# A change to a kernel

A Trainium2 kernel in raw Bass. Each change is traced through the code before it is run; then its result is given, and at the end why.

## The inputs

From the reference program:

~~~python
D_MODEL = 1024
BATCH = 1
SEQ = 1024
DEPTH = 1
EPS = 1e-6
RWKV_HEADS = 8
RWKV_HEAD_DIM = 64
D_RWKV = RWKV_HEADS * RWKV_HEAD_DIM
DECAY_LORA = 64
AAA_LORA = 64
GATE_LORA = 128
LN_X_EPS = 64e-5
MLA_HEADS = 8
QK_NOPE_DIM = 64
QK_ROPE_DIM = 32
QK_HEAD_DIM = QK_NOPE_DIM + QK_ROPE_DIM
V_HEAD_DIM = 64
D_MLA = MLA_HEADS * V_HEAD_DIM
Q_LORA = 256
KV_LORA = 128
ROPE_THETA = 10000.0
Q_BLOCK = 128
RWKV_COLS = 3 * D_RWKV + DECAY_LORA + AAA_LORA + GATE_LORA
MLA_COLS = Q_LORA + KV_LORA + QK_ROPE_DIM
N_BRANCHES = 2
D_IN = RWKV_COLS + MLA_COLS + N_BRANCHES * D_MODEL
D_BRANCH = 512
N_GROUPS = 4
EXPERTS_PER_GROUP = 8
N_EXPERTS = N_GROUPS * EXPERTS_PER_GROUP
TOP_K = 2
D_EXPERT = 256
kernel_name = "hybrid_rwkv7_mla_hmoe_adaln_block"
~~~

The reference program's inputs, by name, type and shape:

~~~text
x: float32 [1, 1024, 1024]
c: float32 [1, 1024]
positions: int32 [1, 1024]
w_ada: float32 [1, 1024, 6144]
b_ada: float32 [1, 6144]
g_norm_mix: float32 [1, 1024]
w_in: float32 [1, 1024, 4256]
mu_shift: float32 [1, 1792]
w0: float32 [1, 512]
w_decay_up: float32 [1, 64, 512]
a0: float32 [1, 512]
w_a_up: float32 [1, 64, 512]
w_g_up: float32 [1, 128, 512]
k_k: float32 [1, 512]
k_a: float32 [1, 512]
r_k: float32 [1, 8, 64]
ln_x_w: float32 [1, 512]
ln_x_b: float32 [1, 512]
g_q_a: float32 [1, 256]
w_uq: float32 [1, 256, 768]
g_kv_a: float32 [1, 128]
w_ukv: float32 [1, 128, 1024]
q_norm: float32 [1, 96]
k_norm: float32 [1, 96]
w_branch: float32 [1, 2, 512, 1024]
w_out: float32 [1, 1024, 1024]
g_norm_ffn: float32 [1, 1024]
w_router_group: float32 [1, 1024, 4]
b_router_group: float32 [1, 4]
w_router_expert: float32 [1, 1024, 32]
b_router_expert: float32 [1, 32]
w_e_gate: float32 [1, 32, 1024, 256]
w_e_up: float32 [1, 32, 1024, 256]
w_e_down: float32 [1, 32, 256, 1024]
~~~

## The kernel

This version passes the check below. Parts that the changes do not touch are left out, as marked.

~~~python
import math
from contextlib import ExitStack, contextmanager
import numpy as np
import concourse.bass as bass
from concourse import mybir
P = 128
D = 1024
SEQ = 1024
KD = D // P
NT = SEQ // P
EPS = 1e-6
HEADS = 8
N = 64
D_RWKV = HEADS * N
CT = D_RWKV // P
# ... lines 16 to 20 left out
QKD = 96
# ... lines 22 to 27 left out
CHUNK = 64
# ... lines 29 to 36 left out
AX = mybir.AxisListType
# ... lines 38 to 98 left out
    for _ in range(3):
# ... lines 100 to 111 left out
def build(nc, x, c, w_ada, b_ada, g_norm_mix, g_norm_ffn, w_decay_up, w_a_up, w_g_up, g_q_a, w_uq, g_kv_a,
# ... lines 113 to 123 left out
    with ctx:
        def sb(st, name, shape, dt=f32):
            return st.enter_context(nc.sbuf_tensor(name, shape, dt))
# ... lines 127 to 137 left out
        def sems(st, *names):
            return [sem(st, n) for n in names]
# ... lines 140 to 147 left out
                    def _(pool):
                        for s_ in taken:
                            pool.sem_clear(s_)
                taken.clear()
        ps = ctx.enter_context(nc.psum_tensor("ps", [P, 8, 512], f32))
# ... lines 153 to 158 left out
        YTM = sb(ctx, "YTM", [P, CT, SEQ])
# ... lines 160 to 169 left out
        def C(name):
            a, b = CONST[name]
            return cst[:, a:b]
# ... lines 173 to 178 left out
        class Rows:
            def __init__(self, st, col, bank):
# ... lines 181 to 184 left out
                self.b_in, self.rep_s, self.mm, self.done, self.out = sems(
# ... lines 186 to 194 left out
            def replicate(self, eng):
                eng.tensor_copy(self.crep[:], csig[:].unsqueeze(2).broadcast_to([P, KD, P])).then_inc(self.rep_s, 1)
# ... lines 197 to 216 left out
        with phase() as st:
# ... lines 218 to 222 left out
            const_in, c_in, b_in, c_sig, c_rep, mod_mm, mod_ev, dch = sems(
                st, "const_in", "c_in", "b_in", "c_sig", "c_rep", "mod_mm", "mod_ev", "dch0")
            w_in_s = slots(st, "wada", CH)
            with nc.Block() as block:
                @block.sync
                def _(sp):
                    sp.dma_start(ccol[:], c[0].rearrange("(p k) -> p k", k=KD)).then_inc(c_in, 16)
                    for b in range(CH):
                        sp.dma_start(wbuf[:, b], w_ada_v[:, :, b * 512:(b + 1) * 512]).then_inc(w_in_s[b], 16)
                    for dst, src in ((brow, b_ada[:, 0:2 * D]), (gmix, g_norm_mix)):
                        sp.dma_start(dst[:], src.broadcast_to(list(dst.shape))).then_inc(b_in, 16)
                    sp.dma_start(cst[:], consts).then_inc(const_in, 16)
                    sp.dma_start(pc[:], pcol).then_inc(const_in, 16)
                    sp.wait_ge(const_in, 32)
                @block.scalar
                def _(act):
                    act.wait_ge(c_in, 16)
                    nc.scalar.activation(csig[:], ccol[:], ACT.Sigmoid).then_inc(c_sig, 1)
                @block.vector
                def _(dve):
                    link = Chain(dve, dch)
                    dve.wait_ge(c_sig, 1)
                    link(nc.vector.tensor_tensor(csig[:], csig[:], ccol[:], ALU.mult))
                    nc.vector.tensor_copy(crep[:], csig[:].unsqueeze(2).broadcast_to([P, KD, P])).then_inc(c_rep, 1)
                    dve.wait_ge(b_in, 32)
                    for b in range(CH):
                        dve.wait_ge(mod_mm, b + 1)
                        cols = slice(b * 512, (b + 1) * 512)
                        nc.vector.tensor_tensor(mod[:, cols], ps[:, b], brow[:, cols], ALU.add).then_inc(mod_ev, 1)
                    dve.wait_ge(mod_ev, CH)
                    nc.vector.scalar_tensor_tensor(SC_M, SC_M, 1.0, gmix[:], ALU.add, ALU.mult).then_inc(dch, 1)
                @block.tensor
                def _(pe):
                    pe.wait_ge(c_rep, 1)
                    for b in range(CH):
                        pe.wait_ge(w_in_s[b], 16)
                        for k in range(KD):
                            m = nc.tensor.matmul(ps[:, b], crep[:, k], wbuf[:, b, k],
                                                 start=(k == 0), stop=(k == KD - 1))
                        m.then_inc(mod_mm, 1)
# ... lines 263 to 270 left out
        with phase() as st:
# ... lines 272 to 285 left out
            wm_in, wm_hi, wm_lo, w_hi, w_lo, ssq, root, rstd, h_ready, tr, h_hi, h_lo, z_mm, z_ev, z_done, dif, \
                mla_mm, mla_ev, dch, zm_out, zero = sems(
# ... lines 288 to 291 left out
            with nc.Block() as block:
# ... lines 293 to 320 left out
                def _(act):
# ... lines 322 to 324 left out
                    def mla_out(t):
                        act.wait_ge(mla_mm, t + 1)
                        nc.scalar.activation(zm[:, t], ps[:, 4 + t % 2, 0:MLA_COLS], ACT.Copy).then_inc(mla_ev, 1)
                    for t in range(4):
# ... lines 329 to 331 left out
                        nc.scalar.activation(junk, xt[:, t], ACT.Square, accum_out=ss[:, t:t + 1]).then_inc(ssq, 1)
# ... lines 333 to 360 left out
                    def column_tile(i, b):
                        act.wait_ge(z_mm, 2 * i + (b + 1))
                        nc.scalar.activation(zT[:, bass.ds(2 * i + b, 1), 1:SEQ + 1],
                                             ps[:, 2 * b:2 * b + 2].rearrange("p a n -> p (a n)").unsqueeze(1),
                                             ACT.Copy).then_inc(z_ev, 1)
# ... lines 366 to 372 left out
                def _(dve):
# ... lines 374 to 381 left out
                    for half in range(2):
# ... lines 383 to 387 left out
                        nc.vector.reciprocal(rs[:, cols], rs[:, cols]).then_inc(rstd, 1)
# ... lines 389 to 422 left out
                def _(pe):
# ... lines 424 to 448 left out
                    def column_tile(b):
                        for n in range(2):
                            at = slice(n * 512, (n + 1) * 512)
# ... lines 452 to 472 left out
        with phase() as st:
# ... lines 474 to 478 left out
            up_in, low, up_mm, dec, a_done, kraw, sq_done, ss_mm, nr_ev, dch, kdone, pch = sems(
                st, "up_in", "low", "up_mm", "dec", "a_done", "kraw", "sq_done", "ss_mm", "nr_ev", "dch2",
                "kdone", "pch2")
            with nc.Block() as block:
                @block.sync
                def _(sp):
                    sp.dma_start(wup[0:64], w_decay_up[0]).then_inc(up_in, 16)
                    sp.dma_start(wup[64:128], w_a_up[0]).then_inc(up_in, 16)
                    rows2.load(sp)
                    rows2.store(sp, 1)
                    sp.wait_ge(up_in, 32)
                @block.gpsimd
                def _(pool):
                    rows2.replicate(nc.gpsimd)
                    nc.gpsimd.memset(lw_pad[:, CT * SEQ:], 0.0)
                    for c_ in range(CT):
                        pool.wait_ge(kraw, c_ + 1)
                        if c_ >= 2:
                            pool.wait_ge(ss_mm, c_ - 1)
                        nc.gpsimd.tensor_tensor(sq[:, c_ % 2], kk[:, c_], kk[:, c_], ALU.mult).then_inc(sq_done, 1)
                @block.scalar
                def _(act):
                    nc.scalar.activation(Z(WA)[0:64], Z(WA)[0:64], ACT.Tanh).then_inc(low, 1)
                    nc.scalar.activation(Z(GL), Z(GL), ACT.Sigmoid).then_inc(low, 1)
                    for c_ in range(CT):
                        act.wait_ge(up_mm, 2 * c_ + 1)
                        nc.scalar.activation(lw[:, c_], ps[:, 0:2].rearrange("p a n -> p (a n)"), ACT.Sigmoid,
                                             bias=PC("w0", c_)).then_inc(dec, 1)
                        act.wait_ge(up_mm, 2 * c_ + 2)
                        nc.scalar.activation(aa[:, c_], ps[:, 2:4].rearrange("p a n -> p (a n)"), ACT.Sigmoid,
                                             bias=PC("a0", c_)).then_inc(a_done, 1)
                    for c_ in range(CT):
                        act.wait_ge(ss_mm, c_ + 1)
                        nc.scalar.activation(norm[:, c_], ps[:, 6:8].rearrange("p a n -> p (a n)"), ACT.Sqrt)\
                           .then_inc(nr_ev, 1)
# ... lines 514 to 561 left out
        with phase() as st:
# ... lines 563 to 578 left out
            S = sb(st, "S", [P, 2, CT, N])
# ... lines 580 to 605 left out
            with nc.Block() as block:
                @block.gpsimd
                def _(pool):
# ... lines 609 to 617 left out
                    for j in range(NT):
# ... lines 619 to 628 left out
                        for ch in range(2):
                            end = ex[:, 0, :, (ch + 1) * CHUNK - 1:(ch + 1) * CHUNK]
                            nc.gpsimd.tensor_tensor(dg[:, ch], C("id64").unsqueeze(1).broadcast_to([P, CT, N]),
                                                    end.broadcast_to([P, CT, N]), ALU.mult).then_inc(sm["dg"], 1)
# ... lines 633 to 655 left out
                def _(act):
                    def exponentials():
                        nc.scalar.activation(ex[:, 2:4], ex[:, 2:4], ACT.Exp).then_inc(sm["ex"], 1)
                        nc.scalar.activation(ex[:, 0], cum[:], ACT.Exp).then_inc(sm["ex"], 1)
                        nc.scalar.activation(ex[:, 1], cum[:], ACT.Exp, scale=-1.0).then_inc(sm["ex"], 1)
                    act.wait_ge(sm["pre"], 2)
                    exponentials()
                    for j in range(NT):
# ... lines 664 to 666 left out
                        nc.scalar.activation(tok[:].rearrange("p a c n -> p (a c n)"),
                                             ps[:, 1:4].rearrange("p a n -> p (a n)"), ACT.Copy).then_inc(sm["tok"], 1)
# ... lines 669 to 689 left out
                        for c_ in range(2):
# ... lines 691 to 693 left out
                            nc.scalar.activation(S[:, 1 - c_].rearrange("p c n -> p (c n)"), ps[:, 6 + c_, 0:CT * N],
                                                 ACT.Copy).then_inc(sm["st_ev"], 1)
                @block.vector
                def _(dve):
# ... lines 698 to 715 left out
                    for j in range(NT):
# ... lines 717 to 735 left out
                        for g in range(2):
                            for hp in range(2):
                                wait("pair", 2 * g + hp + 1)
# ... lines 739 to 772 left out
                def _(pe):
                    pe.wait_ge(init, 1 + CT)
                    pe.sem_inc(over, 1)
                    for j in range(NT):
# ... lines 777 to 780 left out
                                m = nc.tensor.transpose(ps[:, bank, c_ * P:(c_ + 1) * P], src[:, c_], C("ident"))
# ... lines 782 to 795 left out
                        for c_ in range(CT):
# ... lines 797 to 799 left out
                            for i, src in enumerate((bd, kd)):
                                for hp in range(2):
                                    half = slice(64 * hp, 64 * hp + 64)
                                    for rows in CHROWS:
                                        at = (c_ % 2) * 4 * CHUNK + i * 2 * CHUNK
# ... lines 805 to 861 left out
                        for h in range(HEADS):
                            c_, half = head(h)
                            at = slice(c_ * N, (c_ + 1) * N)
# ... lines 865 to 870 left out
                        for c_ in range(CT):
                            at = slice(c_ * N, (c_ + 1) * N)
# ... lines 873 to 920 left out
        with phase() as st:
# ... lines 922 to 930 left out
            wg_in, cent, sq_s, var_s, root, yn, tr, gm, aff, fin, y_out, dch = sems(
# ... lines 932 to 934 left out
            with nc.Block() as block:
                @block.sync
                def _(sp):
                    sp.dma_start(wg[:], w_g_up[0]).then_inc(wg_in, 16)
                    sp.dma_start(gffn[:], g_norm_ffn).then_inc(rows4.b_in, 16)
                    rows4.load(sp)
                    sp.wait_ge(fin, 2 * NT)
                    sp.dma_start(yr_dram, yT[:].rearrange("p c s -> p (c s)")).then_inc(y_out, 16)
                    rows4.store(sp, 2)
                    sp.wait_ge(y_out, 16)
                @block.vector
                def _(dve):
                    link = Chain(dve, dch)
                    for t in range(NT):
# ... lines 949 to 954 left out
                        if t:
                            dve.wait_ge(sq_s, t)
                            nc.vector.tensor_reduce(var[:, (t - 1) * HEADS:t * HEADS], by_head(sq[:, (t - 1) % 2]),
                                                    AX.X, ALU.add).then_inc(var_s, 1)
                    dve.wait_ge(sq_s, NT)
                    nc.vector.tensor_reduce(var[:, (NT - 1) * HEADS:], by_head(sq[:, (NT - 1) % 2]),
                                            AX.X, ALU.add).then_inc(var_s, 1)
                    dve.wait_ge(var_s, NT)
                    nc.vector.tensor_scalar(var[:], var[:], 1.0 / N, LN_EPS, ALU.mult, ALU.add).then_inc(var_s, 1)
# ... lines 964 to 987 left out
                def _(pool):
                    rows4.replicate(nc.gpsimd)
                @block.scalar
                def _(act):
# ... lines 992 to 998 left out
                    for t in range(NT):
# ... lines 1000 to 1002 left out
                        for c_ in range(CT):
                            nc.scalar.activation(part[:, t % 2, c_], ps[:, t % 2, c_ * P:(c_ + 1) * P], ACT.Identity,
                                                 scale=PC("ln_w", c_), bias=PC("ln_b", c_)).then_inc(aff, 1)
                @block.tensor
                def _(pe):
# ... lines 1008 to 1010 left out
                    for t in range(NT):
# ... lines 1012 to 1015 left out
                        for c_ in range(CT):
                            m = nc.tensor.transpose(ps[:, t % 2, c_ * P:(c_ + 1) * P], yc[:, t, c_ * P:(c_ + 1) * P],
                                                    C("ident"))
# ... lines 1019 to 1025 left out
        QK, QB = 2 * HEADS, 3
        with ExitStack() as st5:
            qkT = sb(st5, "qkT", [P, QK, SEQ])
            vv = sb(st5, "vv", [P, NT, HEADS, N])
            with phase() as st:
                zm = sb(st, "zm5", [P, NT, MLA_COLS])
                wuq = sb(st, "wuq", [P, 2, HEADS * QKD])
                wukv = sb(st, "wukv", [P, HEADS * P])
                g_lat = sb(st, "g_lat", [P, Q_LORA + KV_LORA])
                g_row = sb(st, "g_row", [P, 2, QKD])
                gain = sb(st, "gain", [P, QK, QKD])
# ... lines 1037 to 1045 left out
                qk = sb(st, "qk", [P, QB, QK, QKD])
                sqk = sb(st, "sqk", [P, QK, QKD])
# ... lines 1048 to 1050 left out
                z_in, z_out, m_in, w_in5, lat, root, dch, ang_s, trig_s, zn_s, trl, trl_ev, up, q_ev, v_ev, k_ev, pe_ev, sq_s, \
                    ssn_s, nroot, nrm, gained, roped, trq, trq_a, trq_d, gain_s = sems(
                        st, "z_in", "z_out", "m_in", "w_in5", "lat", "root5", "dch5", "ang_s", "trig_s", "zn_s", "trl", "trl_ev", "up5",
                        "q_ev", "v_ev", "k_ev", "pe_ev", "sq_s5", "ssn_s", "nroot", "nrm", "gained", "roped", "trq",
                        "trq_a", "trq_d", "gain_s")
                with nc.Block() as block:
                    @block.sync
                    def _(sp):
                        sp.dma_start(zm[:].rearrange("p t n -> p (t n)"), zm_dram).then_inc(m_in, 16)
                        sp.dma_start(posi[:], pos).then_inc(m_in, 16)
                        sp.dma_start(g_row[:].rearrange("p a n -> p (a n)"),
                                     qk_gain.broadcast_to([P, 2 * QKD])).then_inc(m_in, 16)
                        sp.dma_start(g_lat[:, 0:Q_LORA], g_q_a.broadcast_to([P, Q_LORA])).then_inc(m_in, 16)
                        sp.dma_start(g_lat[:, Q_LORA:], g_kv_a.broadcast_to([P, KV_LORA])).then_inc(m_in, 16)
                        sp.dma_start(wuq[:], w_uq[0].rearrange("(k p) n -> p k n", p=P)).then_inc(w_in5, 16)
                        sp.dma_start(wukv[:], w_ukv[0]).then_inc(w_in5, 16)
                        sp.wait_ge(z_in, 1)
                        free = y_dram[SURE * P:].rearrange("(a b p) d -> a p b d", p=P, b=8)
                        for a_ in range(free.shape[0]):
                            sp.dma_start(free[a_], zrow[:].unsqueeze(1).broadcast_to([P, 8, D])).then_inc(z_out, 16)
                        sp.wait_ge(z_out, 16 * free.shape[0])
                    @block.gpsimd
                    def _(pool):
# ... lines 1074 to 1082 stand in the diff
                                pool.wait_ge(trq, 4 * (t - QB + 1))
                            nc.gpsimd.tensor_copy(
                                qk[:, t % QB, HEADS:, N:QKD],
                                zm[:, t, Q_LORA + KV_LORA:].unsqueeze(1).broadcast_to([P, HEADS, ROPE])).then_inc(pe_ev, 1)
                        rope_keys(0)
                        for t in range(NT):
                            if t + 1 < NT:
                                rope_keys(t + 1)
                            pool.wait_ge(nrm, t + 1)
                            nc.gpsimd.tensor_tensor(qk[:, t % QB], qk[:, t % QB], gain[:], ALU.mult)\
                              .then_inc(gained, 1)
                    @block.scalar
                    def _(act):
                        act.wait_ge(m_in, 80)
                        n = 0
                        for t in range(NT):
                            for i, (a, b) in enumerate(((0, Q_LORA), (Q_LORA, Q_LORA + KV_LORA))):
# ... lines 1100 to 1102 left out
                                nc.scalar.activation(junk[:, 0:b - a], zm[:, t, a:b], ACT.Square,
                                                     accum_out=sl[:, i, t:t + 1]).then_inc(lat, 1)
# ... lines 1105 to 1109 left out
                        def latents_out(t):
                            act.wait_ge(trl, t + 1)
                            nc.scalar.activation(znT[:, t % 2].rearrange("p a n -> p (a n)"), ps[:, t % 2, 0:3 * P],
                                                 ACT.Copy).then_inc(trl_ev, 1)
                        def queries_out(t):
# ... lines 1115 to 1117 left out
                            nc.scalar.activation(qk[:, t % QB, 0:HEADS].rearrange("p (a h) n -> p a (h n)", a=2),
                                                 ps[:, 2:4, 0:4 * QKD], ACT.Copy).then_inc(q_ev, 1)
# ... lines 1120 to 1125 left out
                        def values_out(t):
                            kv = ps[:, 4:6].rearrange("p a n -> p (a n)").rearrange("p (h n) -> p h n", n=P)
                            nc.scalar.activation(vv[:, t], kv[:, :, N:P], ACT.Copy).then_inc(v_ev, 1)
# ... lines 1129 to 1136 left out
                        for t in range(NT):
# ... lines 1138 to 1143 left out
                            for g in (0, 2):
                                act.wait_ge(trq, 4 * t + g + 1)
                                nc.scalar.activation(qkT[0:QKD, 4 * g:4 * g + 4, t * P:(t + 1) * P],
                                                     ps[0:QKD, 6 + g % 2].rearrange("p (h n) -> p h n", h=4), ACT.Copy)\
                                   .then_inc(trq_a, 1)
                    @block.vector
                    def _(dve):
# ... lines 1151 to 1155 left out
                        link(nc.vector.tensor_tensor(ang[:], posf[:].unsqueeze(2).broadcast_to([P, NT, 16]),
                                                     C("freq").unsqueeze(1).broadcast_to([P, NT, 16]), ALU.mult))
# ... lines 1158 to 1183 left out
                        def keys_out(t):
# ... lines 1185 to 1188 left out
                            nc.vector.tensor_copy(qk[:, t % QB, HEADS:, 0:N], kv[:, :, 0:N]).then_inc(k_ev, 1)
                        def mean_squares(t):
                            dve.wait_ge(sq_s, t + 1)
                            nc.vector.tensor_reduce(ssn[:, t], sqk[:], AX.X, ALU.add).then_inc(ssn_s, 1)
# ... lines 1193 to 1204 left out
                        for t in range(NT):
                            b = t % QB
                            dve.wait_ge(nroot, t + 1)
                            link(nc.vector.reciprocal(ssn[:, t], ssn[:, t]))
                            nc.vector.tensor_tensor(qk[:, b], qk[:, b],
                                                    ssn[:, t].unsqueeze(2).broadcast_to([P, QK, QKD]), ALU.mult)\
# ... lines 1211 to 1222 left out
                            for i in range(2):
                                tri = trig[:, i, t].unsqueeze(1).broadcast_to([P, QK, 16])
                                for j in range(2):
                                    link(nc.vector.tensor_tensor(rot[:, i, j], qk[:, b, :, N + 16 * j:N + 16 * j + 16],
                                                                 tri, ALU.mult))
                            nc.vector.tensor_tensor(qk[:, b, :, N:N + 16], rot[:, 1, 0], rot[:, 0, 1],
                                                    ALU.subtract).then_inc(roped, 1)
                            nc.vector.tensor_tensor(qk[:, b, :, N + 16:QKD], rot[:, 1, 1], rot[:, 0, 0],
# ... lines 1231 to 1236 left out
                    def _(pe):
                        pe.wait_ge(w_in5, 32)
                        def latent_transposes(t):
# ... lines 1240 to 1242 left out
                            for i in range(3):
                                m = nc.tensor.transpose(ps[:, t % 2, i * P:(i + 1) * P],
                                                        zn[:, t % 2, i * P:(i + 1) * P], C("ident"))
                            m.then_inc(trl, 1)
                        def up_projections(t):
# ... lines 1248 to 1252 left out
                            for i in range(2):
                                for k in range(2):
                                    nc.tensor.matmul(ps[:, 2 + i, 0:4 * QKD], znT[:, t % 2, k],
                                                     wuq[:, k, i * 4 * QKD:(i + 1) * 4 * QKD],
# ... lines 1257 to 1259 left out
                                                     start=True, stop=True)
                            m.then_inc(up, 1)
                        for t in range(2):
                            latent_transposes(t)
                            up_projections(t)
                        for t in range(NT):
                            if t + 2 < NT:
                                latent_transposes(t + 2)
                                up_projections(t + 2)
                            pe.wait_ge(roped, 2 * t + 2)
                            for g in range(4):
                                done = trq_d if g % 2 else trq_a
                                if 2 * t + g // 2:
                                    pe.wait_ge(done, 2 * t + g // 2)
                                for i in range(4):
                                    m = nc.tensor.transpose(ps[0:QKD, 6 + g % 2, i * P:(i + 1) * P],
# ... lines 1276 to 1301 stand in the diff
                                w_ = min(512, i * P - a)
                                nc.tensor.matmul(ps[:, bank + a // 512, 0:w_], q, kT_[:, a:a + w_], start=True, stop=True)
# ... lines 1304 to 1400 stand in the diff
        with phase() as st:
            M = alias("M", [P, 2, KD, SEQ])
            G = sb(st, "G", [P, 2, KD, SEQ])
            hs = alias("hs", [P, 2, KD, SEQ])
            hraw = sb(st, "hraw", [P, 2, KD, SEQ])
            wh = alias("wh7", [P, 2, 1024])
            gt = sb(st, "gt7", [P, 2, 1024])[:, 0]
            wl = alias("wl7", [P, 2, 1024])
            wraw = sb(st, "wraw7", [P, 2, 1024])
            hh, hl = hs[:, 0], hs[:, 1]
            yl, yh = yr[:, 0:CT], yr[:, CT:2 * CT]
            ml, mh = M[:, 0], M[:, 1]
            vh = hs[:, 0, 0:CT]
            wo_l = hs[:, 1]
            PIECE = 2
            def wo_h(k):
                return hs[:, 0, (k + CT) % KD]
            y_in, wo_in, gt_in, x_in7, w_hi, w_lo, h_hi, h_lo, y_hi, y_lo, v_hi, v_lo, g_mm, g_ev, b_mm, mer, m_add, \
                m_hi, m_lo, wo_hi, wo_lo, o_mm, o_ev, o_add = sems(
# ... lines 1420 to 1428 left out
            with nc.Block() as block:
                @block.sync
                def _(sp):
# ... lines 1432 to 1458 left out
                    sp.dma_start(gt, mod_dram[:, 2 * D:3 * D].broadcast_to([P, D])).then_inc(gt_in, 16)
                @block.tensor
                def _(pe):
                    def gate_tile(i, br, first):
# ... lines 1463 to 1465 left out
                        for k in range(KD):
# ... lines 1467 to 1469 left out
                            for n in range(2):
                                at = slice(n * 512, (n + 1) * 512)
                                m = three(ps[:, 4 * br + n], (wh[:, br, cols], wl[:, br, cols]),
                                          (hh[:, k, at], hl[:, k, at]), k, KD)
# ... lines 1474 to 1479 left out
                    def branch_tile(i, b, first):
                        pe.wait_ge(w_lo, 2 * i + (b + 1 + N_GATES))
                        for br, mov in enumerate(((yh, yl), (vh, v_lo7))):
# ... lines 1483 to 1488 left out
                            for n in range(2):
                                at = slice(n * 512, (n + 1) * 512)
# ... lines 1491 to 1501 left out
                    for t in range(NT):
                        if t >= 4:
                            pe.wait_ge(o_ev, t - 3)
                        rows = slice(t * P, (t + 1) * P)
                        for k in range(KD):
# ... lines 1507 to 1509 left out
                            for n in range(2):
                                at = slice(n * 512, (n + 1) * 512)
# ... lines 1512 to 1515 left out
                def _(act):
# ... lines 1517 to 1536 left out
                    for br in range(2):
                        gate(KD - 1, br)
                        if br:
                            high_part(vh, YTM[:]).then_inc(v_hi, 1)
# ... lines 1541 to 1560 left out
                def _(dve):
# ... lines 1562 to 1578 left out
                    low_part(v_lo7[:], YTM[:], vh).then_inc(v_lo, 1)
# ... lines 1580 to 1611 left out
                    for t in range(NT):
# ... lines 1613 to 1616 left out
                        nc.vector.tensor_tensor(tmp, flat(ps[:, 2 * (t % 4):2 * (t % 4) + 2]),
                                                gt, ALU.mult).then_inc(o_ev, 1)
                        dve.wait_ge(o_ev, t + 1)
                        nc.vector.tensor_tensor(x1[:, t], x1[:, t], tmp, ALU.add).then_inc(o_add, 1)
        with phase() as st:
# ... lines 1622 to 1637 left out
            both = sb(st, "both", [P, NT, NE])
# ... lines 1639 to 1645 left out
            mods, ssq, msq, root, h2_s, h2_mid, tr, tr_ev, lmm, lg_s, dch, ge, gx, mm8, z_s, plc, tb_s, x1_out = sems(
# ... lines 1647 to 1650 left out
            with nc.Block() as block:
                @block.sync
                def _(sp):
                    sp.dma_start(scf[:], mod_dram[:, 4 * D:5 * D].broadcast_to([P, D])).then_inc(mods, 16)
                    sp.dma_start(shf[:], mod_dram[:, 3 * D:4 * D].broadcast_to([P, D])).then_inc(mods, 16)
                    sp.dma_start(wr[:], w_router).then_inc(mods, 16)
                    sp.dma_start(br_[:], b_router.broadcast_to([P, NG + NE])).then_inc(mods, 16)
                    sp.dma_start(tok_i[:], tokens).then_inc(mods, 16)
                    sp.dma_start(x1_dram, x1[:].rearrange("p t d -> p (t d)")).then_inc(x1_out, 16)
                    for t in range(NT):
                        sp.wait_ge(h2_s, t + 1)
                        sp.dma_start(h2_v[t], h2[:, t % 3]).then_inc(h2_out[t % 3], 16)
                    sp.wait_ge(x1_out, 16)
                    for b in range(3):
                        sp.wait_ge(h2_out[b], 16 * len(range(b, NT, 3)))
                @block.gpsimd
                def _(pool):
                    nc.gpsimd.memset(zero_i[:], 0).then_inc(z_s, 1)
                    pool.wait_ge(z_s, 1)
                    pool.dma_start(slot_dram.rearrange("(p b) a -> p (b a)", p=P), zero_i[:]).then_inc(scattered, 16)
                    pool.wait_ge(scattered, 16)
                    pool.wait_ge(mods, 80)
                    pool.wait_ge(plc, 2)
                    for i in range(2):
                        for t in range(NT):
                            pool.indirect_dma_start(
                                out=slot_dram, in_=tok_i[:, t:t + 1], in_offset=None,
                                out_offset=bass.IndirectOffsetOnAxis(ap=place[:, i, t:t + 1].bitcast(u32), axis=0),
                            ).then_inc(scattered, 16)
                    pool.wait_ge(scattered, 16 + 2 * NT * 16)
                @block.scalar
                def _(act):
                    for t in range(NT):
                        if t:
                            act.wait_ge(ssq, t)
                        nc.scalar.activation(junk[:], x1[:, t], ACT.Square, accum_out=ss[:, t:t + 1]).then_inc(ssq, 1)
                    act.wait_ge(msq, 1)
                    nc.scalar.activation(ss[:], ss[:], ACT.Sqrt).then_inc(root, 1)
                    for t in range(NT):
                        for g in range(2):
# ... lines 1691 to 1693 left out
                            nc.scalar.activation(h2T[:, t % 2, 4 * g:4 * g + 4].rearrange("p a b -> p (a b)"),
                                                 ps[:, 2 * (t % 2) + g], ACT.Copy).then_inc(tr_ev, 1)
                    act.wait_ge(ge, 1)
                    nc.scalar.activation(g1[:], g1[:], ACT.Exp).then_inc(gx, 1)
                    act.wait_ge(ge, 2)
                    nc.scalar.activation(m1[:, 2], m1[:, 2], ACT.Exp).then_inc(gx, 1)
                @block.vector
                def _(dve):
# ... lines 1702 to 1725 left out
                    def wide(ap, n):
                        return ap.unsqueeze(2).broadcast_to([P, NT, n])
# ... lines 1728 to 1735 left out
                    V.tensor_tensor(g1[:], G, wide(gsum[:], NG), ALU.subtract).then_inc(ge, 1)
# ... lines 1737 to 1786 left out
                def _(pe):
# ... lines 1788 to 1810 left out
                    nc.tensor.matmul(ps[:, 6, 0:NT * NE], C("before"), sel, start=True, stop=True)
                    nc.tensor.matmul(ps[:, 7, 0:NT * NE], C("ones"), sel, start=True, stop=True).then_inc(mm8, 1)
        xst.close()
        with phase() as st:
# ... lines 1815 to 1824 left out
            gt_in, xt_s, xt_ev, gmm, sg_s, hid_mid, hid_s, ht, ht_ev, dmm, y_ev, stored, listed = sems(
# ... lines 1826 to 1835 left out
            with nc.Block() as block:
                @block.sync
                def _(sp):
                    sp.dma_start(gt[:], mod_dram[:, 5 * D:6 * D].broadcast_to([P, D])).then_inc(gt_in, 16)
                    n = steps(sp)
                    with sp.Fori(0, n) as i:
                        for b in range(B):
                            e = sp.value_load(table[0:1, bass.ds(B * i + b, 1)], min_val=0, max_val=NE - 1)
                            one = lambda v: v[bass.ds(e, 1)].rearrange("a p k n -> (a p) k n")
                            m = B * i + b
                            sp.wait_ge(gmm, m + (1 - B + FREE))
                            sp.dma_start(gu[:, b, 0], one(wg_v)).then_inc(gu_in[b], 16)
                            sp.dma_start(gu[:, b, 1], one(wu_v)).then_inc(gu_in[b], 16)
                            sp.wait_ge(dmm, 2 * m + (2 - 2 * B + FREE))
                            sp.dma_start(dn[:, b], one(wd_v)).then_inc(dn_in[b], 16)
# ... lines 1851 to 1868 left out
                def _(pe):
                    n = steps(pe)
                    for s_ in (gmm, dmm, xt_s, ht):
                        pe.sem_inc(s_, FREE)
# ... lines 1873 to 1878 left out
                                last = nc.tensor.transpose(ps[:, g, j * P:(j + 1) * P], rows[:, 4 * g + j], C("ident"))
# ... lines 1880 to 1886 left out
                            last = nc.tensor.transpose(ps[:, 4, k * P:(k + 1) * P], hrows[:, k], C("ident"))
# ... lines 1888 to 1930 left out
                def _(act):
# ... lines 1932 to 1934 left out
                    for s_ in y_out:
                        act.sem_inc(s_, 16)
                    def rows_in(m, b):
                        act.wait_ge(gmm, m + (1 - B + FREE))
                        for g in range(2):
                            act.wait_ge(xt_s, 2 * m + (g + 1 + FREE))
                            nc.scalar.activation(xT[:, b, 4 * g:4 * g + 4].rearrange("p a n -> p (a n)"),
                                                 ps[:, g], ACT.Copy).then_inc(xt_ev, 1)
# ... lines 1943 to 1998 left out
        with phase() as st:
# ... lines 2000 to 2003 left out
            acc, acc2, = sems(st, "acc", "acc2")
# ... lines 2005 to 2008 left out
                def _(pool):
                    for t in range(NT):
                        for i in range(2):
                            pool.indirect_dma_start(
                                out=rows[:, 2 * t + i], out_offset=None, in_=y_dram,
                                in_offset=bass.IndirectOffsetOnAxis(ap=place[:, i, t:t + 1].bitcast(u32), axis=0))\
                                .then_inc(r_in[2 * t + i], 16)
                @block.vector
                def _(dve):
                    for t in range(NT):
                        dve.wait_ge(x1_in[t], 16)
                        for i in range(2):
                            dve.wait_ge(r_in[2 * t + i], 16)
                            if i:
                                dve.wait_ge(acc, 2 * t + 1)
                            nc.vector.scalar_tensor_tensor(x1[:, t], rows[:, 2 * t + i], top[:, i, t:t + 1], x1[:, t],
                                                           ALU.mult, ALU.add).then_inc(acc, 1)
                @block.sync
                def _(sp):
                    for t in range(NT):
                        sp.dma_start(x1[:, t], x1_v[:, t]).then_inc(x1_in[t], 16)
                    for t in range(NT):
                        sp.wait_ge(acc, 2 * t + 2)
                        sp.dma_start(out_v[t], x1[:, t]).then_inc(o_out, 16)
                    sp.wait_ge(o_out, 16 * NT)
# ... lines 2034 to 2045 left out
~~~

## The check

Each version is built for the chip and then run in the instruction-level simulator with its race detector on. The run must end, and the outputs must be finite and agree with the reference within bounds. A version can fail by a data race, a semaphore race, a deadlock, NaN or inf, wrong values, a read of memory that it has not written, or a refusal by the build. The simulator fills memory that was never written with NaN and refuses most reads of bytes that still belong to an earlier tile. The race detector takes semaphore waits and drains, with what follows from them, as order. Queue order serves between TensorE's matmuls and transposes, except in the row-tile case below; on another engine it does not order a compute instruction's write after an earlier compute instruction's read, whatever the distance. It also counts as data races, when nothing orders them, two engines on one PSUM bank and 32-partition quadrant, reads included; two matmuls from different row tiles of one tiling mode into one bank and quadrant; and two Pool instructions in which different Q7 cores both read or both write the same 16 partitions, the cores being counted from each operand's start partition. A wait on an engine's compute instruction covers its earlier compute instructions. Most reads of SBUF or PSUM bytes last written under another tensor's name are refused, padding included.

## Change 1, to the kernel above

~~~diff
--- before.py
+++ after.py
@@ -1074,9 +1074,9 @@
                         nc.gpsimd.memset(zrow[:], 0.0).then_inc(z_in, 1)
                         pool.wait_ge(m_in, 80)
                         for i in range(2):
-                            nc.gpsimd.tensor_copy(gain[:, i * HEADS:(i + 1) * HEADS],
-                                                  g_row[:, i].unsqueeze(1).broadcast_to([P, HEADS, QKD]))\
-                              .then_inc(gain_s, 1)
+                            nc.gpsimd.tensor_scalar(gain[:, i * HEADS:(i + 1) * HEADS],
+                                                    g_row[:, i].unsqueeze(1).broadcast_to([P, HEADS, QKD]),
+                                                    1.0 if i else QKD ** -0.5, None, ALU.mult).then_inc(gain_s, 1)
                         pool.wait_ge(gain_s, 2)
                         def rope_keys(t):
                             if t >= QB:
@@ -1276,26 +1276,49 @@
                                                             qk[:, t % QB, 4 * g + i], C("ident"))
                                 m.then_inc(trq, 1)
             with phase() as st:
-                prob = sb(st, "prob", [P, 2, SEQ])
-                pT = sb(st, "pT", [P, 2, NT, P])
-                orow = sb(st, "orow", [P, NT, D_RWKV])
+                prob = sb(st, "prob", [P, 3, SEQ])
+                pT = sb(st, "pT", [P, 4, NT, P])
+                ob = sb(st, "ob", [P, 2, 2 * P])
+                rbc = sb(st, "rbc", [P, 2, 2, N])
+                identr = sb(st, "identr", [P, P], f32r)
+                causalr = sb(st, "causalr", [P, P], f32r)
                 nmax = sb(st, "nmax", [P, HEADS * NT])
                 rsum = sb(st, "rsum", [P, HEADS * NT])
-                s_mm, mx, nm, e_s, rec, tp, tp_d, tp_a, av, o_ev, tf, tf_ev = sems(
-                    st, "s_mm", "mx", "nm", "e_s", "rec", "tp", "tp_d", "tp_a", "av", "o_ev", "tf", "tf_ev")
-                items = [(h, i) for h in range(HEADS) for i in range(NT)]
-                wide = [n for n, (h, i) in enumerate(items) if i >= 4]
-                SCALE = QKD ** -0.5
+                masks, s_mm, nm, e_s, rec, rb, tp, tp_d, tp_a, av, o_ev, o_mul = sems(
+                    st, "masks", "s_mm", "nm", "e_s", "rec", "rb", "tp", "tp_d", "tp_a", "av", "o_ev", "o_mul")
+                items = [(2 * p + hp, i) for p in range(HEADS // 2) for q in range(NT // 2) for hp in range(2)
+                         for i in (NT - 1 - q, q)]
+                pairs = [(p, i) for p in range(HEADS // 2) for q in range(NT // 2) for i in (NT - 1 - q, q)]
+                NI = len(items)
+                def wide(n):
+                    return n % 2 == 0
                 def wides(n):
-                    return sum(w < n for w in wide)
+                    return (n + 1) // 2
+                def pair_of(n):
+                    return 2 * (n // 4) + n % 2
+                def items_of(m):
+                    n = 4 * (m // 2) + m % 2
+                    return n, n + 2
+                def score_bank(n):
+                    return (0, 6, 2, 6)[n % 4]
+                def score(n):
+                    h, i = items[n]
+                    bank = score_bank(n)
+                    if wide(n):
+                        return ps[:, bank:bank + 2].rearrange("p a n -> p (a n)")[:, 0:(i + 1) * P]
+                    return ps[:, bank, 0:(i + 1) * P]
+                def row_sum(n):
+                    return 2 * pair_of(n) + (n % 4) // 2
+                OB = 7
                 with nc.Block() as block:
                     @block.tensor
                     def _(pe):
                         def scores(n):
                             h, i = items[n]
-                            if n >= 2:
-                                pe.wait_ge(e_s, n - 1)
-                            bank = 2 * (n % 2)
+                            back = 4 if wide(n) else 2
+                            if n >= back:
+                                pe.wait_ge(e_s, n - back + 1)
+                            bank = score_bank(n)
                             q = qkT[0:QKD, h, i * P:(i + 1) * P]
                             kT_ = qkT[0:QKD, HEADS + h]
                             for a in range(0, i * P, 512):
@@ -1304,97 +1327,124 @@
                             at = (i % 4) * P
                             o = ps[:, bank + i // 4, at:at + P]
                             nc.tensor.matmul(o, q, kT_[:, i * P:(i + 1) * P], start=True, stop=False)
-                            nc.tensor.matmul(o, C("ident"), C("causal"), start=False, stop=True).then_inc(s_mm, 1)
+                            nc.tensor.matmul(o, identr[:], causalr[:], start=False, stop=True).then_inc(s_mm, 1)
                         def turn(n):
                             h, i = items[n]
                             pe.wait_ge(e_s, n + 1)
                             if n:
                                 pe.wait_ge(tp_d, n)
-                            if wides(n):
+                            if wide(n) and n:
                                 pe.wait_ge(tp_a, wides(n))
                             for k in range(i + 1):
                                 m = nc.tensor.transpose(ps[:, 4 + k // 4, (k % 4) * P:(k % 4 + 1) * P],
-                                                        prob[:, n % 2, k * P:(k + 1) * P], C("ident"))
+                                                        prob[:, n % 3, k * P:(k + 1) * P], C("ident"))
                             m.then_inc(tp, 1)
-                        def values(n):
-                            h, i = items[n]
-                            pe.wait_ge(tp_d, n + 1)
-                            if wides(n + 1):
-                                pe.wait_ge(tp_a, wides(n + 1))
-                            if n >= 2:
-                                pe.wait_ge(o_ev, n - 1)
+                        def values(m):
+                            p, i = pairs[m]
+                            two = items_of(m)
+                            pe.wait_ge(rb, m + 1)
+                            if m:
+                                pe.wait_ge(o_ev, m)
+                            nc.tensor.matmul(ps[:, OB, P:2 * P], rbc[:, m % 2].rearrange("p a n -> p (a n)"), C("ident"),
+                                             start=True, stop=True)
+                            pe.wait_ge(tp_d, two[1] + 1)
+                            if m % 2 == 0:
+                                pe.wait_ge(tp_a, wides(two[1] + 1))
                             for k in range(i + 1):
-                                m = nc.tensor.matmul(ps[:, 6 + n % 2, 0:N], pT[:, n % 2, k], vv[:, k, h],
-                                                     start=(k == 0), stop=(k == i))
-                            m.then_inc(av, 1)
+                                for hp in range(2):
+                                    j = nc.tensor.matmul(ps[64 * hp:64 * hp + 64, OB, 0:P], vv[:, k, 2 * p + hp],
+                                                         pT[:, two[hp] % 4, k], start=(k == 0), stop=(k == i))
+                            j.then_inc(av, 1)
+                        pe.wait_ge(masks, 2)
                         scores(0)
-                        for n in range(len(items)):
-                            if n + 1 < len(items):
-                                scores(n + 1)
+                        scores(1)
+                        for n in range(NI):
+                            if wide(n) and n + 2 < NI:
+                                scores(n + 2)
                             turn(n)
-                            if n:
-                                values(n - 1)
-                        values(len(items) - 1)
-                        pe.wait_ge(o_ev, len(items))
-                        for t in range(NT):
-                            if t >= 2:
-                                pe.wait_ge(tf_ev, t - 1)
-                            for c_ in range(CT):
-                                m = nc.tensor.transpose(ps[:, t % 2, c_ * P:(c_ + 1) * P],
-                                                        orow[:, t, c_ * P:(c_ + 1) * P], C("ident"))
-                            m.then_inc(tf, 1)
+                            if not wide(n) and n + 2 < NI:
+                                scores(n + 2)
+                            if n % 4 == 3:
+                                values(n // 4 * 2)
+                            if n % 4 == 0 and n:
+                                values(n // 4 * 2 - 1)
+                        values(len(pairs) - 1)
+                    @block.gpsimd
+                    def _(pool):
+                        def scaled(m):
+                            p, i = pairs[m]
+                            pool.wait_ge(o_ev, m + 1)
+                            nc.gpsimd.tensor_tensor(YTM[:, p, i * P:(i + 1) * P], ob[:, m % 2, 0:P], ob[:, m % 2, P:],
+                                                    ALU.mult).then_inc(o_mul, 1)
+                        for m in range(len(pairs)):
+                            pool.wait_ge(rec, m + 1)
+                            if m >= 2:
+                                pool.wait_ge(av, m - 1)
+                            nc.gpsimd.tensor_copy(rbc[:, m % 2],
+                                                  rsum[:, 2 * m:2 * m + 2].unsqueeze(2).broadcast_to([P, 2, N]))\
+                              .then_inc(rb, 1)
+                            if m >= 2:
+                                scaled(m - 2)
+                        scaled(len(pairs) - 2)
+                        scaled(len(pairs) - 1)
                     @block.scalar
                     def _(act):
+                        def exponentials(n):
+                            h, i = items[n]
+                            act.wait_ge(nm, n + 1)
+                            if n >= 3:
+                                act.wait_ge(tp, n - 2)
+                            at = row_sum(n)
+                            nc.scalar.activation(prob[:, n % 3, 0:(i + 1) * P], score(n), ACT.Exp, bias=nmax[:, n:n + 1],
+                                                 accum_out=rsum[:, at:at + 1]).then_inc(e_s, 1)
+                        nc.scalar.activation(identr[:], C("ident"), ACT.Copy).then_inc(masks, 1)
+                        nc.scalar.activation(causalr[:], C("causal"), ACT.Copy).then_inc(masks, 1)
+                        exponentials(0)
+                        exponentials(1)
                         for n, (h, i) in enumerate(items):
-                            act.wait_ge(nm, n + 1)
-                            if n >= 2:
-                                act.wait_ge(tp, n - 1)
-                            bank = 2 * (n % 2)
-                            s_ = ps[:, bank:bank + 2].rearrange("p a n -> p (a n)")[:, 0:(i + 1) * P]
-                            nc.scalar.activation(prob[:, n % 2, 0:(i + 1) * P], s_, ACT.Exp, bias=nmax[:, n:n + 1],
-                                                 scale=SCALE, accum_out=rsum[:, n:n + 1]).then_inc(e_s, 1)
-                            if i >= 4:
+                            if wide(n):
                                 act.wait_ge(tp, n + 1)
-                                if n >= 2:
-                                    act.wait_ge(av, n - 1)
-                                nc.scalar.activation(pT[:, n % 2, 4:i + 1].rearrange("p k n -> p (k n)"),
+                                if n >= 4:
+                                    act.wait_ge(av, pair_of(n - 4) + 1)
+                                nc.scalar.activation(pT[:, n % 4, 4:i + 1].rearrange("p k n -> p (k n)"),
                                                      ps[:, 5, 0:(i - 3) * P], ACT.Copy).then_inc(tp_a, 1)
+                            if n + 2 < NI:
+                                exponentials(n + 2)
                     @block.vector
                     def _(dve):
                         def peak(n):
+                            dve.wait_ge(s_mm, n + 1)
+                            nc.vector.tensor_reduce(nmax[:, n:n + 1], score(n), AX.X, ALU.max, negate=True).then_inc(nm, 1)
+                        def turned(n):
                             h, i = items[n]
-                            dve.wait_ge(s_mm, n + 1)
-                            bank = 2 * (n % 2)
-                            s_ = ps[:, bank:bank + 2].rearrange("p a n -> p (a n)")[:, 0:(i + 1) * P]
-                            nc.vector.tensor_reduce(nmax[:, n:n + 1], s_, AX.X, ALU.max).then_inc(mx, 1)
-                            dve.wait_ge(mx, n + 1)
-                            nc.vector.tensor_scalar(nmax[:, n:n + 1], nmax[:, n:n + 1], -SCALE, None, ALU.mult)\
-                              .then_inc(nm, 1)
-                        def out_rows(n):
-                            h, i = items[n]
-                            dve.wait_ge(rec, n + 1)
-                            dve.wait_ge(av, n + 1)
-                            nc.vector.tensor_scalar(orow[:, i, h * N:(h + 1) * N], ps[:, 6 + n % 2, 0:N],
-                                                    rsum[:, n:n + 1], None, ALU.mult).then_inc(o_ev, 1)
+                            dve.wait_ge(tp, n + 1)
+                            if n >= 4:
+                                dve.wait_ge(av, pair_of(n - 4) + 1)
+                            k = min(4, i + 1)
+                            nc.vector.tensor_copy(pT[:, n % 4, 0:k].rearrange("p k n -> p (k n)"), ps[:, 4, 0:k * P])\
+                              .then_inc(tp_d, 1)
+                        def reciprocals(m):
+                            dve.wait_ge(e_s, items_of(m)[1] + 1)
+                            nc.vector.reciprocal(rsum[:, 2 * m:2 * m + 2], rsum[:, 2 * m:2 * m + 2]).then_inc(rec, 1)
+                        def out_rows(m):
+                            dve.wait_ge(av, m + 1)
+                            if m >= 2:
+                                dve.wait_ge(o_mul, m - 1)
+                            nc.vector.tensor_copy(ob[:, m % 2], ps[:, OB, 0:2 * P]).then_inc(o_ev, 1)
                         peak(0)
-                        for n, (h, i) in enumerate(items):
-                            if n + 1 < len(items):
-                                peak(n + 1)
-                            dve.wait_ge(e_s, n + 1)
-                            nc.vector.reciprocal(rsum[:, n:n + 1], rsum[:, n:n + 1]).then_inc(rec, 1)
-                            dve.wait_ge(tp, n + 1)
-                            if n >= 2:
-                                dve.wait_ge(av, n - 1)
-                            k = min(4, i + 1)
-                            nc.vector.tensor_copy(pT[:, n % 2, 0:k].rearrange("p k n -> p (k n)"), ps[:, 4, 0:k * P])\
-                              .then_inc(tp_d, 1)
-                            if n:
-                                out_rows(n - 1)
-                        out_rows(len(items) - 1)
-                        for t in range(NT):
-                            dve.wait_ge(tf, t + 1)
-                            nc.vector.tensor_copy(YTM[:, :, t * P:(t + 1) * P],
-                                                  ps[:, t % 2].rearrange("p (c n) -> p c n", c=CT)).then_inc(tf_ev, 1)
+                        peak(1)
+                        for n in range(NI):
+                            if wide(n) and n + 2 < NI:
+                                peak(n + 2)
+                            turned(n)
+                            if n % 4 >= 2:
+                                reciprocals(pair_of(n))
+                            if not wide(n) and n + 2 < NI:
+                                peak(n + 2)
+                            if n and n % 4 < 2:
+                                out_rows(n // 4 * 2 - 2 + n % 4)
+                        out_rows(len(pairs) - 2)
+                        out_rows(len(pairs) - 1)
         xst = ctx.enter_context(ExitStack())
         yr = alias("yr7", [P, NT, D])
         x1 = sb(xst, "x1", [P, NT, D])
~~~

### Trace

1. Hunks.
- Hunk 1: Pool builds `gain` by `tensor_scalar`, q half times QKD^-0.5; `gain_s` unchanged.
- Hunk 2: `prob` 3 slots, `pT` 4 slots, new `ob`, `rbc`, `identr`, `causalr` (f32r); `orow` gone; new semaphores `masks, rb, o_mul`; new item order; score banks (0,6,2,6); OB=7; `e_s` wait with back 4 or 2.
- Hunk 3: mask matmul on f32r operands; `turn`, `values` per pair into bank 7; new Pool block writing `YTM`; ACT Exp without scale; DVE max with `negate=True`; the final transposes (`tf`, `tf_ev`) removed.

2. Scale. Heads 0..7 of `qk` are queries, so `gain[:,0:8]` scales all 96 q columns. Rope is linear and follows the gain, so scores arrive scaled. Exp with bias -max and scale 1 matches. The causal addend is now unscaled, hence more negative than before. The definition of `f32r` is not printed, and the Trainium skill does not say whether an ACT Copy into float32r or `negate=True` is accepted.

3. Indices. n=0..3: (h0,i7),(h0,i0),(h1,i7),(h1,i0); n=4..7: (0,6),(0,1),(1,6),(1,1). Even n has i in 7..4, odd n has i in 0..3. pairs[0]=(0,7) has items (0,2); pairs[1]=(0,0) has (1,3); pairs[31]=(3,3) has (61,63). `row_sum`: n=0→0, 2→1, 1→2, 3→3, 63→63. `rsum[:,2m:2m+2]` is thus hp0, hp1 of pair m. Narrow scores span at most 512 columns, with `bank + i//4` = 6, so bank 7 stays free for OB.

4. Score banks. PE order: scores0, scores1, scores2, turn0, turn1, scores3, scores4, turn2, turn3, scores5, values0, scores6, turn4, values1. Scores are issued in index order, so `s_mm` = n+1 names scores(n). scores(3) on bank 6 waits `e_s`≥2, which is exp(1). scores(4) on banks 0-1 waits `e_s`≥1; scores(6) on banks 2-3 waits `e_s`≥3. Each exp waits `nm`≥n+1, so the DVE read precedes the ACT read and both precede the overwrite. Peaks also run in index order.

5. Transpose banks 4 and 5. turn(n) waits `tp_d`≥n, covering turned(n-1) on bank 4. Odd n writes bank 4 only. turn(2) waits `tp_a`≥wides(2)=1, the copy of n=0; turn(62) waits 31, the copy of n=60. DVE reads bank 4 and ACT reads bank 5, different banks. Could ACT copy(n) read bank 5 under a later write? The next writer is turn(n+2), held by `tp_a`.

6. `prob` slot n%3. exp(n) waits `tp`≥n-2, which is turn(n-3), the last reader of that slot. For n=3: `tp`≥1, slot 0. turn(n) waits `e_s`≥n+1 before reading.

7. `pT` slot n%4. turned(4) waits `av`≥pair_of(0)+1=1; turned(5) 2; turned(6) 1; turned(7) 2. These are the values calls reading slots 0/2 and 1/3. The ACT copy carries the same wait. values(0) waits `tp_d`≥3 and `tp_a`≥wides(3)=2; values(30) with items (60,62) waits `tp_d`≥63 and `tp_a`≥32, the full count. Every block k≤i is written before its read.

8. Bank 7. The matmul of `rbc` [128 tokens, 128] against `ident` gives out[hp*64+n, token] = reciprocal of that token, columns 128:256. The value matmuls give out[64hp+d, token] in columns 0:128, K=128, so these are column tiles of one row tile. Does one `start=True` clear the other group's bits? The Trainium skill, PSUM — Partial Sum Buffer, states that the clear covers only the quadrants written and clears bits, not data. hp0 writes quadrants 0-1 and hp1 quadrants 2-3, so the groups are independent and the reciprocal columns survive. `pe.wait_ge(o_ev, m)` precedes the first write, and out_rows(m) waits `av`≥m+1 from the last matmul. That page also states that matmuls complete in program order, so this covers the earlier ones.

9. `rsum`, `rbc`, `ob`. reciprocals(0) at n=2 waits `e_s`≥3; reciprocals(1) at n=3 waits 4; `rec` counts in m order. Pool copy m waits `rec`≥m+1 and `av`≥m-1, which is values(m-2), the last reader of slot m%2. PE waits `rb`≥m+1. out_rows(m) waits `o_mul`≥m-1, which is scaled(m-2). scaled(m) waits `o_ev`≥m+1. All Pool operands are SBUF and start at partition 0, so each Q7 core keeps its own 16 partitions.

10. `YTM[:, p, tokens]`. Partition 64hp+d is channel p*128+64hp+d, as the removed transposes produced. All 4×8 blocks are written once. Removed waits (`mx`, `tf`, `tf_ev`, `o_ev` final) belonged only to removed work.

11. Liveness.
- DVE order: peak0,1,2, turned0, turned1, peak3, peak4, turned2, rec0, turned3, rec1, peak5, peak6, turned4, out0, turned5, peak7, out1.
- ACT order: exp0, exp1, copy0, exp2, exp3, copy2, exp4, exp5, copy4.
- scores4 needs exp0 only, so peak4 precedes turned2 safely. turn2 needs exp2 and copy0, both available. exp3 needs peak3 and turn0. turn3 needs turned2.
- values0 needs rb1 (rec0), turned2 and copy2. scores6 needs exp2. turn4 needs exp4, turned3 and copy2.
- turned4 needs turn4 and av1, then out0. values1 waits `o_ev`≥1 and rb2, both reachable. turn5 follows, then turned5 with av2.
- peak7 needs scores7, which needs exp5, which needs peak5 and `tp`≥3. out1 follows.
- n=6: scores8, turn6, rec2; Pool m=2 waits av1, copies, then scaled0 waits out0. values2 at n=7 needs rb3 and out1. out2 at n=8 needs scaled0; out3 at n=9 needs scaled1, issued after copy 3 (rec3, av2).
- The tail: values30 at n=63 needs `o_ev`≥30, from out29 at n=61. values31 needs out30, which needs scaled28, issued after copy 30. rb32 needs rec31 and av30. out31 needs scaled29, issued after copy 31. No cycle forms.

12. Same-engine neighbours. The ACT mask copies reach PE through `masks`≥2. Exps write distinct `rsum` columns, DVE peaks distinct `nmax` columns. ACT rewrites of `pT` are ordered through `av`. In one accumulation group an fp32 matmul is followed by an f32r one into the same output; both operands of the latter share a dtype, and 1.0 and 0.0 are exact. Space: `prob` +4 KiB, `pT` +8 KiB, `ob` 2 KiB, `rbc` 1 KiB, masks 1 KiB, against `orow` -16 KiB, net zero.

13. Weighing. No race, cycle or index fault appeared. The riskiest new access is the `rbc` matmul into bank 7 after the DVE read of the previous pair, closed by `pe.wait_ge(o_ev, m)`. The residual risk is a build refusal over f32r or `negate=True`, which printed lines do not decide. The forecast is a pass.

Verdict before the run: it passes the check (chance of passing: 80 in 100).

### Result

The version failed with a data race.

~~~text
PsumBankConflict: PSUM bank conflict (core 0): DVE READ(ps) and the earlier PE WRITE(ps) both use PSUM bank 7, partitions 0-31, and nothing orders them: the earlier instruction is PE instruction #4994 and engine DVE is only synchronized with PE instructions through #4993.
Prior Instruction I-7859 :  PE Matmult wait:S[o_ev]>=1 out=[dt.float32@ps_set+3712:[[4096, 128], [1, 128]]] in=[dt.float32@cst_set:[[1545, 128], [1, 128]], dt.float32@rbc_set+128:[[256, 128], [1, 128]]] start_tensor_calc=True stop_tensor_calc=True tile_size=(128, 128) tile_position=(0, 0) 
Current Instruction I-9401 : DVE TensorCopy wait:S[av]>=1 out=[dt.float32@ob_set:[[512, 128], [1, 256]]] in=[dt.float32@ps_set+3584:[[4096, 128], [1, 256]]]  update:S[o_ev]++1
~~~

## Trying a fix

The message pairs the DVE copy of `out_rows(0)` (`av`>=1, `ob` slot 0) with the PE reciprocal matmul of `values(1)` (`o_ev`>=1, `rbc_set+128`, slot 1), both on bank 7. That wait should need `out_rows(0)`. The change's guard `if n and n % 4 < 2` also holds at n=1, where the index is 0 - 2 + 1 = -1. `out_rows(-1)` waits for `av`>=0, copies bank 7 into slot 1 and raises `o_ev` to 1. `values(1)` then overwrites bank 7 before `out_rows(0)` reads it, and every later `o_ev` wait is one short, those in `scaled` included. The repair must drop that extra call at its source; raising the waits would keep a stray copy. The PE guards give no negative index.

~~~diff
--- before.py
+++ after.py
@@ -1442,5 +1442,5 @@
                             if not wide(n) and n + 2 < NI:
                                 peak(n + 2)
-                            if n and n % 4 < 2:
+                            if n >= 4 and n % 4 < 2:
                                 out_rows(n // 4 * 2 - 2 + n % 4)
                         out_rows(len(pairs) - 2)
~~~

The calls become 0, 1 at n=4, 5, up to 28, 29 at n=60, 61, then 30 and 31: 32 increments, so `o_ev`>=m names `out_rows(m - 1)`. The stricter wait brings a deadlock risk, but `values(1)` needs only `out_rows(0)`, which needs turn 4 and `av`>=1; later pairs repeat this with `scaled(m - 2)` already reachable. No space or semaphore changes. A numerical fault or a later conflict hidden by the early stop is the remaining risk. Chance of passing: 90 in 100.

The patched version passed the check.

The run confirms that the check passes once `out_rows(-1)` is gone; it did not run on a chip. The patch cures the fault: `o_ev` again rises once per pair, 32 times, so `values(m)` and `scaled(m)` wait for the copies they name. It gives up no part of the change and no intended overlap, since the removed copy did no useful work. The printed code shows no other place to mend.

## Why change 1 failed

The deciding rule is in the message and in the Trainium skill, PSUM — Partial Sum Buffer: two engines on one bank and quadrant need a semaphore between them. Before the change `out_rows(n - 1)` stood under `if n:`, so its index began at 0, and `values` waited for the copy of two items back on alternating banks.

A chip would be harmed. That page states that an overlapping PE write and DVE read raise a collision error with wrong data.

The trace in hindsight. Step 11 went wrong. Its DVE order reads "turned0, turned1, peak3, peak4" and leaves out the call that the guard admits between peak3 and peak4.

Steps 8 and 13 found the right access but took `pe.wait_ge(o_ev, m)` as closing it without counting the increments of `o_ev`: 1+30+2 = 33 against 32 pairs.

The shift falsifies other lines of step 11. The `o_ev` wait of `values(2)` is met by out0, not out1; that of `values(30)` by out28, not out29; that of `values(31)` by out29, not out30. Its "scaled0 waits out0" is false too: `o_ev`≥1 is met by `out_rows(-1)`, and only Pool's earlier wait `rec`≥3 keeps `scaled(0)` behind out0.

Step 9's "scaled(m) waits `o_ev`≥m+1" quotes the code correctly, but the wait no longer orders the read at the tail: `scaled(30)` is released by out29 and can read `ob` before out30, and `scaled(31)` is released by out30 and can read it before out31. The run stopped before it could show either. The patched version does not have that fault.

To carry over. When a software-pipelined loop calls a lagging stage under a guard such as `if n and n % 4 < 2`, evaluate guard and index on each of the first trips. A negative index can pass silently: here `-1 % 2` is 1, a valid slot, and the wait `av`>=0 is always met. Then count the stage's semaphore increments against the values that other engines wait for.
